# A change to a kernel

A Trainium2 kernel in Tile for eight cores. Each change is traced through the code before it is run; then its result is given, and at the end why.

## The inputs

From the reference program:

~~~python
D_MODEL = 1024
BATCH = 1
SEQ = 2048
DEPTH = 1
D_MIX = D_MODEL
S5_WIDTH = D_MIX // 4
S5_GROUP = 16
S5_GROUPS = S5_WIDTH // S5_GROUP
S5_STATE = 64
S5_MIN_DECAY = 1e-4
GLA_WIDTH = D_MIX // 2
GLA_HEADS = 4
GLA_DV = GLA_WIDTH // GLA_HEADS
GLA_DK = GLA_DV // 2
GLA_KEY_WIDTH = GLA_HEADS * GLA_DK
GLA_GATE_RANK = 16
GLA_TAU = 16.0
GLA_CHUNK = 64
LRU_WIDTH = D_MIX - S5_WIDTH - GLA_WIDTH
LRU_BLOCKS = 8
LRU_BLOCK = LRU_WIDTH // LRU_BLOCKS
LRU_CONV = 4
LRU_C = 8.0
D_FF = 4 * D_MODEL
DEEPNORM_ALPHA = (2 * DEPTH) ** 0.25
DEEPNORM_BETA = (8 * DEPTH) ** -0.25
LN_EPS = 1e-5
RMS_EPS = 1e-6
SPLIT_SIZES = (S5_WIDTH, GLA_KEY_WIDTH, GLA_KEY_WIDTH, GLA_WIDTH, GLA_WIDTH,
               GLA_GATE_RANK, LRU_WIDTH, LRU_WIDTH)
D_IN = sum(SPLIT_SIZES)
kernel_name = 'hymba_style_s5_gla_rglru_deepnorm'
_first_inputs = setup_float32
_narrow_inputs = setup_float32
~~~

## The kernel

This version passes the check below. Parts that the changes do not touch are left out, as marked.

~~~python
import math
from contextlib import ExitStack
import numpy as np
import concourse.bass as bass
import concourse.tile as tile
from concourse import mybir
from concourse.masks import make_identity
from concourse.replica_groups import get_cc_xor_peer_info
F32 = mybir.dt.float32
BF16 = mybir.dt.bfloat16
ALU = mybir.AluOpType
ACTF = mybir.ActivationFunctionType
# ... lines 13 to 19 left out
GROUP = [list(range(8))]
# ... lines 21 to 46 left out
def kernel(tc: tile.TileContext, ins: dict, outs: list) -> None:
    nc = tc.nc
    out = outs[0]
    V, A, G, T = nc.vector, nc.scalar, nc.gpsimd, nc.tensor
    act = A.activation
    pid = nc.sync.partition_id()
    gpid = G.partition_id()
    tbl = nc.inline_tensor(_pid_table(), name="pid_tbl")
    crow = nc.inline_tensor(_const_row(), name="const_row")
    with ExitStack() as es:
        W = es.enter_context(tc.sbuf_pool(name="wts", bufs=1))
        psp = es.enter_context(tc.psum_pool(name="ps", bufs=1))
        P = es.enter_context(tc.sbuf_pool(name="persist", bufs=1))
        bst = ExitStack()
        S = bst.enter_context(tc.sbuf_pool(name="stageB", bufs=1))
        es.enter_context(tc.manual_schedule(engines={ENG.PE, ENG.Activation, ENG.DVE, ENG.SP, ENG.Pool}))
# ... lines 63 to 66 left out
        def t1(shape, name, dt=BF16):
            return S.tile(shape, dt, name=name, tag="t1", bufs=10)
        def t2(shape, name, dt=F32):
            return S.tile(shape, dt, name=name, tag="t2", bufs=14)
        def t4(shape, name, dt=F32):
            return S.tile(shape, dt, name=name, tag="t4", bufs=4)
# ... lines 73 to 76 left out
        x_own = t4([128, 2, 1024], "x_own", BF16)
        xv = ins["x"][0, :, :]
        for t in range(2):
            nc.sync.dma_start(out=x_own[:, t, :], in_=xv[bass.ds(pid * 256 + t * 128, 128), :])
        x_halo = t2([3, 1024], "x_halo", BF16)
        nc.sync.dma_start(out=x_halo[:], in_=xv[bass.ds(((pid + 7) % 8) * 256 + 253, 3), :])
        ldw(1792, 2064)
        ptb = P.tile([128, 32], F32, name="ptb")
        nc.sync.dma_start(out=ptb[:], in_=tbl[bass.ds(pid, 1), :].to_broadcast([128, 32]))
# ... lines 86 to 99 left out
        nc.sync.dma_start(out=prawb[0:8, :], in_=ins["ln1_g"][0].rearrange("(a b) -> a b", a=8))
        nc.sync.dma_start(out=prawb[8:16, :], in_=ins["ln1_b"][0].rearrange("(a b) -> a b", a=8))
        wglu = S.tile([128, 2, 256], BF16, name="wglu")
        nc.sync.dma_start(out=wglu[:], in_=ins["s5_w_glu"][0].rearrange("(k p) c -> p k c", p=128))
        ctb = S.tile([128, 2, 32], F32, name="ctb")
        bb = S.tile([128, 2, 32], F32, name="bb")
# ... lines 106 to 112 stand in the diff
        selp = S.tile([128, 4, 320], BF16, name="selp")
        dm = S.tile([128, 4, 16], F32, name="dm")
        dm1 = S.tile([128, 4, 16], F32, name="dm1")
        dm2 = S.tile([128, 4, 16], F32, name="dm2")
        mask = P.tile([128, 128], F32, name="mask")
        for tl in (ctb, bb, czp, bbz, blk):
            V.memset(tl[:], 0.0)
        V.memset(pkA[:, 193:224], 0.0)
# ... lines 121 to 126 left out
        col = lambda ap: ap.unsqueeze(1)
        lamc = [S.tile([128, 1], BF16, name=f"lamc{i}") for i in range(4)]
        cst_t = S.tile([128, 80], F32, name="cst")
        cst = cst_t[:]
        nc.scalar.dma_start(out=lamc[2][:], in_=ins["s5_log_dt"][0].unsqueeze(1).to_broadcast([2, 64]))
        nc.scalar.dma_start(out=lamc[0][:], in_=col(ins["s5_lambda_re"][0].rearrange("g p -> (g p)")))
        nc.scalar.dma_start(out=lamc[1][:], in_=col(ins["s5_lambda_im"][0].rearrange("g p -> (g p)")))
        nc.scalar.dma_start(out=cst, in_=crow[0:1, :].to_broadcast([128, 80]))
        ident = P.tile([128, 128], BF16, name="ident")
        make_identity(nc, ident[:])
# ... lines 137 to 139 left out
        G.dma_start(out=praw1[0:8, :], in_=ins["ln_in_g"][:].rearrange("(a b) -> a b", a=8))
        G.dma_start(out=praw1[8:16, :], in_=ins["ln_in_b"][:].rearrange("(a b) -> a b", a=8))
# ... lines 142 to 147 left out
        def prow(r, n, key):
            src = ins[key][:]
            f = src[0] if len(src.shape) == 2 else src[0].rearrange("a b -> (a b)")
            G.dma_start(out=praw[r:r + n, :], in_=f.rearrange("(a b) -> a b", a=n))
        prow(0, 8, "lru_conv_w")
        prow(8, 2, "lru_conv_b")
        prow(10, 2, "lru_lambda")
        gzT = S.tile([17, 256], BF16, name="gzT")
        V.memset(gzT[:], 1.0)
        pay = P.tile([128, 152], F32, name="pay")
        V.memset(pay[:, 150:152], 0.0)
        for b in range(4):
            V.tensor_copy(out=selp[32 * b:32 * b + 32, b, 96 + 32 * b:128 + 32 * b],
                          in_=ident[32 * b:32 * b + 32, 32 * b:32 * b + 32])
        warm = ps([128, 512], "warm")
        def keep_warm(n):
            for i in range(n):
                T.matmul(warm[:, 128 * (i % 4):128 * (i % 4) + 128], lhsT=ident[:], rhs=ident[:], start=True, stop=True, skip_group_check=True)
        keep_warm(44)
        def ln_a(src_halves, n, pool, nm, eps):
# ... lines 168 to 173 left out
            V.tensor_scalar(out=ve[:n], in0=mv[:n, 1:2], scalar1=eps, scalar2=None, op0=ALU.add)
# ... lines 175 to 177 left out
        xh = t4([128, 2, 1024], "xh", BF16)
# ... lines 179 to 186 left out
        dtc, lr, li, lrdt, thq, thr, thn, dcol = [sc1() for _ in range(8)]
        f1, f2, f3, f4, f5, f6, fre, fim = [sc1() for _ in range(8)]
        A.preload_act_table_set("exp_and_others")
        act(out=dtc, in_=lamc[2][:], func=ACTF.Exp)
        hs_ = S.tile([3, 6], F32, name="hs_")
        xhj = t2([3, 1024], "xhj", BF16)
        act(out=xhj[:], in_=x_halo[:], func=ACTF.Copy, accum_out=hs_[:, 0:1])
        st0 = ln_a([x_own[:, 0, 0:512], x_own[:, 0, 512:1024]], 128, S, "in0", LN_EPS)
        V.tensor_scalar(out=lr, in0=lamc[0][:], scalar1=-1e-4, scalar2=None, op0=ALU.min)
        V.tensor_mul(out=lrdt, in0=lr, in1=dtc)
        V.tensor_scalar(out=thq, in0=lamc[1][:], scalar1=dtc, scalar2=1.0 / (2 * math.pi), op0=ALU.mult, op1=ALU.mult)
        mg = S.tile([128, 80], F32, name="mg")
        act(out=mg[:], in_=cst, func=ACTF.Exp, scale=lrdt)
        A.preload_act_table_set("silu_and_others")
        st1_ = S.tile([128, 2, 6], F32, name="st_in1")
        V.bn_stats(out=st1_[:, 0, :], in_=x_own[:, 1, 0:512])
        V.tensor_scalar(out=thr, in0=thq, scalar1=MAGIC, scalar2=MAGIC, op0=ALU.add, op1=ALU.subtract)
        ln_x(0, *st0)
        G.tensor_scalar(out=hs_[:, 1:2], in0=hs_[:, 0:1], scalar1=-1.0 / 1024.0, scalar2=None, op0=ALU.mult)
        G.dma_start(out=wgu[0:16, :], in_=ins["gla_w_gate_up"][0])
        G.dma_start(out=wgu[16:17, :], in_=ins["gla_b_gate"][:])
        act(out=xhj[:], in_=x_halo[:], func=ACTF.Square, bias=hs_[:, 1:2], accum_out=hs_[:, 2:3])
        V.bn_stats(out=st1_[:, 1, :], in_=x_own[:, 1, 512:1024])
        V.tensor_sub(out=thn, in0=thq, in1=thr)
        mv1 = S.tile([128, 2], F32, name="mv_in1")
        V.bn_aggr(out=mv1[:], in_=st1_[:])
        ph = S.tile([128, 2, 80], F32, name="ph")
        phr = S.tile([128, 2, 80], F32, name="phr")
        V.tensor_scalar(out=ph[:, 0], in0=cst, scalar1=thn, scalar2=None, op0=ALU.mult)
        ve1 = S.tile([128, 1], F32, name="ve_in1")
        V.tensor_scalar(out=ve1[:], in0=mv1[:, 1:2], scalar1=LN_EPS, scalar2=None, op0=ALU.add)
        rs1 = S.tile([128, 1], F32, name="rs_in1")
        G.tensor_tensor(out=rs1[:], in0=ve1[:], in1=cm05[:, 0:1], op=ALU.pow)
        V.tensor_scalar(out=ph[:, 1], in0=cst, scalar1=thn, scalar2=0.25, op0=ALU.mult, op1=ALU.add)
        V.tensor_scalar(out=phr[:], in0=ph[:], scalar1=MAGIC, scalar2=MAGIC, op0=ALU.add, op1=ALU.subtract)
        G.tensor_scalar(out=hs_[:, 3:4], in0=hs_[:, 2:3], scalar1=1.0 / 1024.0, scalar2=LN_EPS, op0=ALU.mult, op1=ALU.add)
        G.tensor_tensor(out=hs_[:, 4:5], in0=hs_[:, 3:4], in1=cm05[0:3, 0:1], op=ALU.pow)
        sc = S.tile([128, 2, 80], F32, name="sc")
        xhh = t2([3, 1024], "xhh", BF16)
        G.dma_start(out=lamc[3][:], in_=ins["s5_d"][0].unsqueeze(0).to_broadcast([4, 32]))
# ... lines 227 to 232 stand in the diff
        ct_ps = ps([128, 2, 16], "ct_ps", BF16)
        PT1 = P.tile([128, 16], F32, name="PT1")
        V.tensor_copy(out=PT1[:], in_=pt1_ps[:])
        ln_x(1, mv1, rs1)
        V.tensor_sub(out=ph[:], in0=ph[:], in1=phr[:])
        act(out=sc[:], in_=ph[:], func=ACTF.Sin, scale=TWO_PI)
# ... lines 239 to 241 left out
        for t in range(2):
            for k in range(8):
                T.transpose(hp[k // 4][:, k % 4, t * 128:(t + 1) * 128], xh[:, t, k * 128:(k + 1) * 128], ident[:])
            if t == 0:
                keep_warm(22)
        for k in range(4):
            V.tensor_scalar(out=hT[:, k, :], in0=hp[0][:, k, :], scalar1=PT1[:, k:k + 1],
                            scalar2=PT1[:, 8 + k:9 + k], op0=ALU.mult, op1=ALU.add)
            act(out=hT[:, 4 + k, :], in_=hp[1][:, k, :], func=ACTF.Identity,
                scale=PT1[:, 4 + k:5 + k], bias=PT1[:, 12 + k:13 + k])
        for i in range(2):
            T.transpose(ct_ps[:, i], craw[:, i, :], ident[0:16, 0:16])
        V.tensor_scalar(out=xhh[:], in0=x_halo[:], scalar1=hs_[:, 1:2], scalar2=hs_[:, 4:5], op0=ALU.add, op1=ALU.mult)
        for g in range(2):
            V.tensor_copy(out=ctb[64 * g:64 * g + 64, :, 16 * g:16 * g + 16], in_=ct_ps[64 * g:64 * g + 64])
        def zT(dst, c0, m, rhs):
            for k in (0, 4, 1, 5, 2, 6, 3, 7):
                T.matmul(dst, lhsT=win[:, k, c0:c0 + m], rhs=rhs(k), start=(k == 0), stop=(k == 7),
                         skip_group_check=True)
        own = lambda k: hT[:, k, :]
        gz_ps = ps([128, 512], "gz_ps")
        zT(gz_ps[0:16, 0:256], 1792, 16, own)
        ptp = ps([128, 16], "ptp", BF16)
        T.transpose(ptp[:], praw[:], ident[0:16, 0:16])
        hph = ps([128, 8, 4], "hph", BF16)
        for k in range(8):
            T.transpose(hph[:, k, 0:3], xhh[:, k * 128:(k + 1) * 128], ident[0:3, 0:3])
# ... lines 269 to 271 left out
        for c in range(2):
            zT(xb_ps[:, c, :], 1808 + 128 * c, 128, own)
        PT = P.tile([128, 16], F32, name="PT")
        V.tensor_copy(out=PT[:], in_=ptp[:])
        spl = S.tile([128, 5, 2], F32, name="spl")
        lam = PT[:, 10:12]
        act(out=spl[:, 0], in_=lam, func=ACTF.Abs)
        act(out=spl[:, 0], in_=spl[:, 0], func=ACTF.Exp, scale=-1.0)
        act(out=spl[:, 0], in_=spl[:, 0], func=ACTF.Ln, bias=1.0)
        xb = t2([128, 2, 260], "xb", BF16)
        act(out=xb[:, :, 4:260], in_=xb_ps[:], func=ACTF.Copy)
        s9 = S.tile([128, 2, 9], F32, name="s9")
        V.tensor_mul(out=s9[:], in0=sc[:, :, 0:9], in1=mg[:, 0:9].unsqueeze(1).to_broadcast([128, 2, 9]))
        are, aim = s9[:, 1, 5:6], s9[:, 0, 5:6]
        V.tensor_mul(out=f1, in0=lamc[1][:], in1=lamc[1][:])
        V.tensor_scalar(out=f2, in0=are, scalar1=-1.0, scalar2=None, op0=ALU.add)
        V.scalar_tensor_tensor(out=f1, in0=lr, scalar=lr, in1=f1, op0=ALU.mult, op1=ALU.add)
        V.tensor_mul(out=f3, in0=aim, in1=lamc[1][:])
        V.reciprocal(out=f1, in_=f1)
        V.tensor_mul(out=f5, in0=f2, in1=lamc[1][:])
        V.scalar_tensor_tensor(out=f4, in0=f2, scalar=lr, in1=f3, op0=ALU.mult, op1=ALU.add)
        V.scalar_tensor_tensor(out=f6, in0=aim, scalar=lr, in1=f5, op0=ALU.mult, op1=ALU.subtract)
        hh1 = S.tile([128, 8, 3], F32, name="hh1")
        V.tensor_tensor(out=hh1[:], in0=hph[:, :, 0:3], in1=PT1[:, 0:8].unsqueeze(2).to_broadcast([128, 8, 3]), op=ALU.mult)
        V.tensor_tensor(out=hTh[:], in0=hh1[:], in1=PT1[:, 8:16].unsqueeze(2).to_broadcast([128, 8, 3]), op=ALU.add)
        V.tensor_mul(out=fre, in0=f4, in1=f1)
        V.tensor_mul(out=fim, in0=f6, in1=f1)
        lg_ps = ps([128, 2, 256], "lg_ps")
        for c in range(2):
            T.matmul(lg_ps[:, c, :], lhsT=wgu[:, c * 128:(c + 1) * 128], rhs=gzT[:], start=True, stop=True,
                     skip_group_check=True)
        for c in range(2):
            zT(gz_ps[:, 256 + 4 * c:259 + 4 * c], 1808 + 128 * c, 128, lambda k: hTh[:, k, :])
        lab = t2([128, 2, 256], "lab")
        act(out=lab[:], in_=lg_ps[:], func=ACTF.Abs)
        act(out=lab[:], in_=lab[:], func=ACTF.Exp, scale=-1.0)
        dg = t2([128, 8, 128], "dg", BF16)
        for h in range(2):
            G.tensor_tensor(out=dg[:, 4 * h:4 * h + 4], in0=ident[:].unsqueeze(1).to_broadcast([128, 4, 128]),
                            in1=PT[:, 4 * h:4 * h + 4].unsqueeze(2).to_broadcast([128, 4, 128]), op=ALU.mult)
        hb = S.tile([128, 4], F32, name="hb")
        G.tensor_scalar(out=hb[:], in0=PT[:, 12:16], scalar1=0.5, scalar2=None, op0=ALU.mult)
        wrbd = S.tile([128, 2, 2, 128], BF16, name="wrbd")
        for i in range(2):
            G.tensor_tensor(out=wrbd[:, i].rearrange("p t (q j) -> p t q j", q=4),
                            in0=wrr[:, i].unsqueeze(2).to_broadcast([128, 2, 4, 32]),
                            in1=blk[:].rearrange("p (q j) -> p q j", q=4).unsqueeze(1).to_broadcast([128, 2, 4, 32]), op=ALU.mult)
        G.tensor_copy(out=pkAb[:, 256:384].rearrange("p (i n) -> p i n", i=2), in_=sc[:, :, 9:73])
        G.tensor_copy(out=pkA[:, 192:193], in_=mg[:, 10:11])
        bt = S.tile([128, 2, 16], F32, name="bt")
        V.tensor_scalar(out=bt[:, 0], in0=braw[:, 1], scalar1=fim, scalar2=None, op0=ALU.mult)
        V.tensor_scalar(out=bt[:, 1], in0=braw[:, 0], scalar1=fim, scalar2=None, op0=ALU.mult)
        for g in range(2):
            r = slice(64 * g, 64 * g + 64)
            V.scalar_tensor_tensor(out=bb[r, 0, 16 * g:16 * g + 16], in0=braw[r, 0], scalar=fre[r], in1=bt[r, 0], op0=ALU.mult, op1=ALU.subtract)
            V.scalar_tensor_tensor(out=bb[r, 1, 16 * g:16 * g + 16], in0=braw[r, 1], scalar=fre[r], in1=bt[r, 1], op0=ALU.mult, op1=ALU.add)
        ep = t2([128, 4, 4, 32], "ep")
        cp = t4([128, 4, 5, 32], "cp")
        def outer(eng, dst, vec, pw, n):
            eng.tensor_tensor(out=dst, in0=vec.unsqueeze(1).to_broadcast([128, n, 32]),
                              in1=pw.unsqueeze(2).to_broadcast([128, n, 32]), op=ALU.mult)
# ... lines 333 to 338 left out
        V.tensor_scalar(out=xb[:, :, 1:4], in0=gz_ps[:, 256:264].rearrange("p (c f) -> p c f", c=2)[:, :, 0:3],
                        scalar1=ptb[:, 24:25], scalar2=None, op0=ALU.mult)
        V.tensor_sub(out=ezv[0], in0=ep[:, 0], in1=ep[:, 1])
        V.tensor_mul(out=pkA[:, 193:223].rearrange("p (i n) -> p i n", i=2)[:, :, 0:7], in0=sc[:, :, 73:80],
                     in1=mg[:, 73:80].unsqueeze(1).to_broadcast([128, 2, 7]))
        V.tensor_add(out=ezv[1], in0=ep[:, 2], in1=ep[:, 3])
        xc_ps = ps([128, 2, 256], "xc_ps")
        for c in range(2):
            for kk in range(4):
                T.matmul(xc_ps[:, c, :], lhsT=dg[:, 2 * kk + c], rhs=xb[:, c, 1 + kk:257 + kk], start=(kk == 0), stop=(kk == 3),
                         skip_group_check=True)
        et_ps = ps([128, 2, 128], "et_ps", BF16)
        for i in range(2):
            T.transpose(et_ps[:, i], ez[:, i], ident[:])
# ... lines 353 to 355 left out
        xcb = t1([128, 2, 256], "xcb")
        for c in range(2):
            V.tensor_scalar(out=xcb[:, c], in0=xc_ps[:, c], scalar1=PT[:, 8 + c:9 + c], scalar2=None, op0=ALU.add)
        nctb = S.tile([128, 2, 32], F32, name="nctb")
        G.tensor_scalar(out=nctb[:], in0=ctb[:], scalar1=-1.0, scalar2=None, op0=ALU.mult)
        czv = [czp[:, i, 96:256].rearrange("p (j c) -> p j c", j=5) for i in range(2)]
# ... lines 362 to 372 stand in the diff
        G.tensor_scalar(out=spl[:, 2], in0=spl[:, 1], scalar1=4.0, scalar2=None, op0=ALU.mult)
        G.tensor_scalar(out=spl[:, 3], in0=spl[:, 1], scalar1=-4.0, scalar2=None, op0=ALU.mult)
        lmn = t2([128, 2, 256], "lmn")
        V.scalar_tensor_tensor(out=lmn[:], in0=lg_ps[:], scalar=0.0, in1=lab[:], op0=ALU.min, op1=ALU.subtract)
        bc = t2([128, 512], "bc")
        V.tensor_tensor_scan(out=bc[:], data0=ones_seg[:].rearrange("p a b -> p (a b)"),
                             data1=lmn[:].rearrange("p a b -> p (a b)"), initial=0.0, op0=ALU.mult, op1=ALU.add)
        k_ps = lps([128, 2, 256], "k_ps")
        u_ps = ps([128, 2, 256], "u_ps")
        zT(u_ps[:, 0, :], 0, 128, own)
        g_ps = [ps([128, 2, 256], f"g_ps{i}") for i in range(2)]
        for i in range(2):
            for c in range(2):
                T.matmul(g_ps[i][:, c, :], lhsT=wrbd[:, i, c, :], rhs=xcb[:, c, :], start=True, stop=True, skip_group_check=True)
        zT(u_ps[:, 1, :], 128, 128, own)
        for c in range(2):
            zT(k_ps[:, c, :], 512 + 128 * c, 128, own)
        v_sb = t2([128, 2, 512], "v_sb", BF16)
        vps = [lps([128, 512], f"vps{t}") for t in range(2)]
        def vmm(t, ks=range(8)):
            for k in ks:
                T.matmul(vps[t][:], lhsT=hT[:, k, t * 128:(t + 1) * 128], rhs=win[:, k, 768:1280], start=(k == 0), stop=(k == 7))
        u_sb = t1([128, 2, 64, 4], "u_sb")
        th = t4([128, 2, 2, 256], "th")
        sth = S.tile([128, 2], F32, name="sth")
        for c in range(2):
            act(out=th[:, 0, c, :], in_=g_ps[0][:, c, :], func=ACTF.Tanh, scale=0.5, bias=hb[:, c:c + 1], accum_out=sth[:, c:c + 1])
        for c in range(2):
            act(out=th[:, 1, c, :], in_=g_ps[1][:, c, :], func=ACTF.Tanh, scale=0.5, bias=hb[:, 2 + c:3 + c])
        act(out=u_sb[:].rearrange("p a n j -> p a (n j)"), in_=u_ps[:], func=ACTF.Copy)
        eb = t2([128, 512], "eb")
        enb = t2([128, 512], "enb")
        act(out=enb[:], in_=bc[:], func=ACTF.Exp, scale=-1.0 / 16.0)
        act(out=eb[:], in_=bc[:], func=ACTF.Exp, scale=1.0 / 16.0)
        uc = t1([128, 8, 64], "uc")
        uc_ps = ps([128, 8, 64], "uc_ps")
        for a in range(8):
            c, b = a // 4, a % 4
            for j in range(4):
                s0 = 96 + 32 * b - 32 * j
                T.matmul(uc_ps[:, a, :], lhsT=selp[:, b, s0:s0 + 128], rhs=u_sb[:, c, :, j], start=(j == 0), stop=(j == 3),
                         skip_group_check=True)
        a_l = t2([128, 2, 256], "a_l")
        tq = t2([128, 2, 256], "tq")
        for c in range(2):
# ... lines 418 to 428 stand in the diff
        for i in range(2):
            for j in range(4):
                T.matmul(t_ps[:], lhsT=bbz[:, i, 96 - 32 * j:224 - 32 * j], rhs=czp[:, i, 96 - 32 * j:224 - 32 * j],
                         start=(n == 0), stop=(n == 7), skip_group_check=True)
                n += 1
        eT = lambda i, a: gpAb[:, a, 128 * i:128 * i + 128]
        w_ps = [ps([128, 8, 64], f"w_ps{i}") for i in range(2)]
        wb = t2([128, 2, 8, 64], "wb", BF16)
        for i in range(2):
            for a in range(8):
                T.matmul(w_ps[i][:, a, :], lhsT=eT(i, a), rhs=uc[:, a, :], start=True, stop=True, skip_group_check=True)
# ... lines 440 to 442 left out
        for c in range(2):
            act(out=tq[:, c, :], in_=th[:, 0, c, :], func=ACTF.Tanh, scale=spl[:, 2, c:c + 1], bias=spl[:, 2, c:c + 1])
        a2 = t2([128, 2, 256], "a2")
        gx = t2([128, 2, 256], "gx")
        V.scalar_tensor_tensor(out=gx[:], in0=th[:, 1], scalar=1.0, in1=xcb[:], op0=ALU.add, op1=ALU.mult)
        ke = t1([128, 4, 2, 64], "ke")
        V.tensor_tensor(out=ke[:].rearrange("p a b c -> p (a b c)"), in0=k_ps[:].rearrange("p a b -> p (a b)"), in1=enb[:], op=ALU.mult)
        ebl = S.tile([128, 4, 2], F32, name="ebl")
        wk = S.tile([128, 4, 2], F32, name="wk")
        wq = S.tile([128, 4, 2], F32, name="wq")
        dtl = P.tile([128, 2, 2], F32, name="dtl")
        V.tensor_copy(out=ebl[:].rearrange("p a b -> p (a b)"), in_=eb[:].rearrange("p (a b) -> p a b", b=64)[:, :, 63])
# ... lines 455 to 475 stand in the diff
        vmm(0, range(4, 8))
        kr_ps = ps([128, 2, 2, 128], "kr_ps", BF16)
        for p in range(2):
            for t in range(2):
                T.transpose(kr_ps[:, p, t, :], kp[:, 2 * p + t].rearrange("p a b -> p (a b)"), ident[:])
        vmm(1)
        q_ps = lps([128, 2, 256], "q_ps")
        zT(q_ps[:, 0, :], 256, 128, own)
        A.preload_act_table_set("sqrt_and_others")
        rt = t4([128, 4, 8, 64], "rt", BF16)
# ... lines 486 to 499 stand in the diff
            V.tensor_tensor_scan(out=gg[:, i].rearrange("p a b -> p (a b)"), data0=mag4[:].rearrange("p a b -> p (a b)"),
                                 data1=rt[:, 2 * i].rearrange("p a b -> p (a b)"), initial=0.0, op0=ALU.mult, op1=ALU.add)
        V.scalar_tensor_tensor(out=tq[:], in0=a2[:], scalar=1.0, in1=tq[:], op0=ALU.add, op1=ALU.mult)
        act(out=tq[:], in_=tq[:], func=ACTF.Sqrt, scale=(0.5 / ALPHA) ** 2)
        kr = t1([128, 2, 2, 128], "kr")
# ... lines 505 to 519 stand in the diff
                p, b = h // 2, 64 * (h % 2)
                T.matmul(st_ps[b:b + 64, t, p, :], lhsT=kr[:, p, t, b:b + 64], rhs=v_sb[:, t, h * 128:(h + 1) * 128],
                         start=True, stop=True, skip_group_check=True)
        zT(q_ps[:, 1, :], 384, 128, own)
        S128 = P.tile([128, 2, 128], F32, name="S128")
        act(out=S128[:], in_=st_ps[:, 0], func=ACTF.Copy)
        A.preload_act_table_set("gelu_apprx_tanh_and_others")
        hl = t2([128, 2, 256], "hl")
        for c in range(2):
            V.tensor_tensor_scan(out=hl[:, c, :], data0=a_l[:, c, :], data1=gx[:, c, :], initial=0.0, op0=ALU.mult, op1=ALU.add)
        pay_b = pay[:, 0:128].bitcast(BF16).rearrange("p (a e) -> p a e", a=2)
        for p in range(2):
            V.scalar_tensor_tensor(out=pay_b[:, p, :], in0=S128[:, p, :], scalar=dtl[:, p, 1:2], in1=st_ps[:, 1, p, :],
                                   op0=ALU.mult, op1=ALU.add)
        fs = S.tile([128, 4, 8], F32, name="fs")
        V.tensor_mul(out=fs[:, 0:2], in0=gg[:, :, :, 63], in1=cs[:, :, 63].unsqueeze(1).to_broadcast([128, 2, 8]))
        V.tensor_mul(out=fs[:, 2:4], in0=gg[:, :, :, 63], in1=sn[:, :, 63].unsqueeze(1).to_broadcast([128, 2, 8]))
# ... lines 537 to 551 stand in the diff
        act(out=PTB[:], in_=ptb_ps[:, 0:17], func=ACTF.Copy)
        ng = P.tile([128, 1], F32, name="ng")
        V.tensor_scalar(out=ng[:], in0=PTB[:, 16:17], scalar1=0.5 / ALPHA, scalar2=None, op0=ALU.mult)
# ... lines 555 to 570 stand in the diff
        def ld_w1(g):
            for hh in range(2):
                c0 = g * 1024 + hh * 512
                nc.sync.dma_start(out=w1[g][:, :, hh * 512:(hh + 1) * 512], in_=w1v[:, :, c0:c0 + 512])
        for g in range(3):
            ld_w1(g)
        sr = t2([128, 2, 512], "sr", BF16)
        tr = t4([128, 2, 512], "tr")
# ... lines 579 to 596 stand in the diff
        scm = t2([128, 2, 4, 128], "scm", BF16)
        s_ps = [ps([128, 4, 128], f"s_ps{par}") for par in range(2)]
        for par in range(2):
            b = 64 * par
            for pt in range(4):
                T.matmul(s_ps[par][:, pt, 0:64], lhsT=ke[b:b + 64, pt].rearrange("p a b -> p (a b)"), rhs=qe[b:b + 64, pt, 0, :],
# ... lines 603 to 633 stand in the diff
                for p in range(2):
# ... lines 635 to 640 stand in the diff
        G.tensor_tensor(out=tw[:, 0], in0=gre, in1=scW[:, 1], op=ALU.mult)
        G.tensor_tensor(out=tw[:, 1], in0=gim, in1=scW[:, 0], op=ALU.mult)
        G.tensor_tensor(out=tw[:, 2], in0=gim, in1=scW[:, 1], op=ALU.mult)
        G.tensor_tensor(out=tw[:, 0], in0=tw[:, 0], in1=tw[:, 1], op=ALU.subtract)
        G.tensor_tensor(out=tw[:, 3], in0=gre, in1=scW[:, 0], op=ALU.mult)
        G.tensor_tensor(out=tw[:, 2], in0=tw[:, 2], in1=tw[:, 3], op=ALU.add)
        gS = [gat[:, q, 0:128].bitcast(BF16).rearrange("p (a e) -> p a e", a=2) for q in range(8)]
# ... lines 648 to 657 stand in the diff
        yT = P.tile([128, 8, 256], BF16, name="yT")
        hc = S.tile([128, 2, 8], F32, name="hc")
        hcb = S.tile([128, 3, 8], BF16, name="hcb")
        hbc = lambda i: hcb[:, i].unsqueeze(2).to_broadcast([128, 8, 64])
        sMi, sMr = gpBb[:, :, 448:512], gpBb[:, :, 512:576]
        hx = t4([128, 4, 8, 64], "hx", BF16)
        V.tensor_reduce(out=hc[:, 0], in_=tw[:, 0], axis=AXX, op=ALU.add)
        V.tensor_copy(out=hcb[:, 0], in_=hc[:, 0])
        sb0 = t1([128, 2, 2, 128], "sb0")
        act(out=sb0[:, 0], in_=sp_ps[:], func=ACTF.Copy)
        for p in range(2):
            V.scalar_tensor_tensor(out=sb0[:, 1, p], in0=sp_ps[:, p], scalar=dtl[:, p, 0:1], in1=S128[:, p],
                                   op0=ALU.mult, op1=ALU.add)
        V.tensor_reduce(out=hc[:, 1], in_=tw[:, 2], axis=AXX, op=ALU.add)
        V.tensor_scalar(out=hcb[:, 2], in0=hc[:, 1], scalar1=-1.0, scalar2=None, op0=ALU.mult)
        V.tensor_copy(out=hcb[:, 1], in_=hc[:, 1])
        G.tensor_tensor(out=hx[:, 3], in0=sMi, in1=hbc(0), op=ALU.mult)
# ... lines 675 to 691 stand in the diff
        rr = S.tile([128, 8], F32, name="rr")
        pieces = [(h % 2, t, h // 2, h) for t in range(2) for h in range(4)]
# ... lines 694 to 699 stand in the diff
        for i, cc_ in ((0, 0), (1, 0), (2, 1), (3, 1)):
            for a in range(8):
                T.matmul(y_ps[:, a, :], lhsT=cz(cc_, a), rhs=hx[:, i, a, :], start=False, stop=(i == 3),
                         skip_group_check=True)
        yc = t1([128, 8, 64], "yc")
        act(out=yc[:], in_=y_ps[:], func=ACTF.Gelu_apprx_tanh)
        yg = t2([128, 2, 4, 128], "yg", BF16)
        def ygated(t):
            for ix, (par, t_, p, h) in enumerate(pieces):
                if t_ == t:
                    V.scalar_tensor_tensor(out=yg[:, t, h, :], in0=o_ps[par][:, t, p, :], scalar=rr[:, ix:ix + 1],
                                           in1=sr[:, t, h * 128:(h + 1) * 128], op0=ALU.mult, op1=ALU.mult)
        ygated(0)
        for c in range(2):
            V.scalar_tensor_tensor(out=yT[:, 6 + c, :], in0=ag[:, c, :], scalar=lc[:, c:c + 1], in1=hg[:, c, :],
                                   op0=ALU.mult, op1=ALU.add)
        ygated(1)
        mx = [[None, None], [None, None]]
        def wo_first(t, n):
            for kk in range(4):
                k = 4 * n + kk
                T.matmul(mx[t][n][:, kk * 128:(kk + 1) * 128], lhsT=hT[:, k, t * 128:(t + 1) * 128], rhs=ident[:],
                         start=(kk == 0), stop=False, skip_group_check=True)
        def wo(t, n, ks, last):
            for k in ks:
                T.matmul(mx[t][n][:], lhsT=yT[:, k, t * 128:(t + 1) * 128], rhs=wout[:, k, n * 512:(n + 1) * 512],
                         start=False, stop=(last and k == ks[-1]), skip_group_check=True)
# ... lines 727 to 733 left out
        for c in range(2):
            for j in range(4):
                for b in range(4):
                    s0 = 96 + 32 * j - 32 * b
                    T.matmul(ys_ps[:, c, :, j], lhsT=selp[:, j, s0:s0 + 128], rhs=yc[:, 4 * c + b, :], start=(b == 0), stop=(b == 3),
                             skip_group_check=True)
        ysT = t1([128, 2, 256], "ysT")
        act(out=ysT[:], in_=ys_ps[:].rearrange("p a n j -> p a (n j)"), func=ACTF.Copy)
        def ygT(t):
            for h in range(4):
                T.transpose(yg_ps[:, h, t * 128:(t + 1) * 128], yg[:, t, h, :], ident[:])
            act(out=yT[:, 2:6, t * 128:(t + 1) * 128], in_=yg_ps[:, :, t * 128:(t + 1) * 128], func=ACTF.Copy, scale=ng[:])
        ygT(0)
        wo_first(1, 0)
        for m in range(2):
            for k in range(2):
                T.matmul(gl_ps[:, m, :], lhsT=wglu[:, k, m * 128:(m + 1) * 128], rhs=ysT[:, k, :], start=(k == 0), stop=(k == 1),
                         skip_group_check=True)
        tg = t2([128, 2, 256], "tg", BF16)
        act(out=tg[:], in_=gl_ps[:], func=ACTF.Tanh, scale=0.5)
# ... lines 754 to 756 left out
        V.tensor_scalar(out=tg[:], in0=tg[:], scalar1=0.5 / ALPHA, scalar2=0.5 / ALPHA, op0=ALU.mult, op1=ALU.add)
        V.tensor_mul(out=yT[:, 0:2, :], in0=tg[:], in1=ysT[:])
# ... lines 759 to 761 left out
        bst.close()
        M = es.enter_context(tc.sbuf_pool(name="mlp", bufs=1, reuse_waits="tile"))
# ... lines 764 to 780 left out
        def w1mm(f_ps, g, r0, r1):
            for m in range(2):
                c_ = (2 * g + m) * 128
                for k in (0, 4, 1, 5, 2, 6, 3, 7):
                    T.matmul(f_ps[:, m, r0:r1], lhsT=w1[c_ // 1024][:, k, c_ % 1024:c_ % 1024 + 128], rhs=h1T[:, k, r0:r1],
                             start=(k == 0), stop=(k == 7), skip_group_check=True)
        def fin(f_ps, g):
            rl = M.tile([128, 2, 256], BF16, name="rl", tag="rl", bufs=3)
            act(out=rl[:], in_=f_ps[:], func=ACTF.Relu, scale=ALPHA ** -0.5)
# ... lines 790 to 795 left out
        def l1_norm(t):
# ... lines 797 to 799 left out
            V.tensor_scalar(out=ve[:], in0=mv[:, 1:2], scalar1=LN_EPS / ALPHA ** 2, scalar2=None, op0=ALU.add)
# ... lines 801 to 806 left out
            act(out=xm[:, t, 512:1024], in_=mx[t][1][:], func=ACTF.Identity, scale=rs[:], bias=nb[:])
        def l1_T(t):
            for i in range(2):
                for k in range(4):
                    T.transpose(h1p[t][i][:, k, :], xm[:, t, (4 * i + k) * 128:(4 * i + k + 1) * 128], ident[:])
        def l1_evac(t):
            for k in range(4):
                r = slice(t * 128, (t + 1) * 128)
                V.tensor_scalar(out=h1T[:, k, r], in0=h1p[t][0][:, k, :], scalar1=PTB[:, k:k + 1], scalar2=PTB[:, 8 + k:9 + k],
                                op0=ALU.mult, op1=ALU.add)
                act(out=h1T[:, 4 + k, r], in_=h1p[t][1][:, k, :], func=ACTF.Identity, scale=PTB[:, 4 + k:5 + k],
# ... lines 818 to 848 left out
        def to_rank0(cc, sem, t, n):
            dst = every[t][:, n]
            src = yo[:, t, n * 512:(n + 1) * 512]
            for arm in tc.SwitchCoreId([ENG.Pool, ENG.SP], n=128):
                rank = arm.logical % 8
                if rank == 0:
                    cc.wait_entry_barrier(synchronizes=[dst])
                    cc.wait_inc(sem, sum(bin(peer(arm, r).peer_dma_mask).count("1") for r in range(1, 8)), acquire=[dst])
                    cols = slice(n * 512, (n + 1) * 512)
                    nc.sync.dma_start(out=ov[t][:, 0, cols], in_=src)
                    nc.sync.dma_start(out=ov[t][:, 1:8, cols], in_=dst[:, 1:8, :])
                else:
                    p = peer(arm, rank)
                    cc.remote_dma(dst[:, rank], src, remote_sem=sem, pid=p.peer_pid, routing_id=p.peer_routing_id,
                                  dma_engine_mask=p.peer_dma_mask)
        with tc.collective(replica_groups=GROUP, shared_outs=[every[0][:], every[1][:]], sems=4) as cc:
            for t in range(2):
# ... lines 866 to 868 left out
                for i, (c0, w) in enumerate(parts):
                    for kk in range(w // 128):
                        k = c0 // 128 + kk
                        T.matmul(fx[i][:, kk * 128:(kk + 1) * 128], lhsT=h1T[:, k, t * 128:(t + 1) * 128], rhs=ident[:],
                                 start=(kk == 0), stop=False, skip_group_check=True)
                    for k in range(32):
                        T.matmul(fx[i][:], lhsT=fT[:, k, t * 128:(t + 1) * 128], rhs=w2[k // 4][:, k % 4, c0:c0 + w],
                                 start=False, stop=(k == 31), skip_group_check=True)
# ... lines 877 to 881 left out
                V.tensor_scalar(out=ve[:], in0=mv[:, 1:2], scalar1=LN_EPS / ALPHA ** 2, scalar2=None, op0=ALU.add)
# ... lines 883 to 887 left out
                V.scalar_tensor_tensor(out=yo[:, t, 0:512], in0=yf[:, t], scalar=rs[:], in1=g2b[:, 1, 0:512],
                                       op0=ALU.mult, op1=ALU.add)
                for i, (c0, w) in enumerate(parts):
                    if i:
                        act(out=xo[:, t, c0 - 512:c0 - 512 + w], in_=fx[i][:], func=ACTF.Identity, scale=rs[:], bias=nb[:])
                to_rank0(cc, cc.sems[2 * t], t, 0)
                V.tensor_mul(out=xo[:, t], in0=xo[:, t], in1=g2b[:, 0, 512:1024])
                V.tensor_add(out=yo[:, t, 512:1024], in0=xo[:, t], in1=g2b[:, 1, 512:1024])
                to_rank0(cc, cc.sems[2 * t + 1], t, 1)
~~~

## The check

Each version is built for the chip and then run in the instruction-level simulator with its race detector on. The run must end, and the outputs must be finite and agree with the reference within bounds. A version can fail by a data race, a semaphore race, a deadlock, NaN or inf, wrong values, a read of memory that it has not written, or a refusal by the build. The simulator fills memory that was never written with NaN and refuses most reads of bytes that still belong to an earlier tile. Tile gives a tile its slot at its first write; tiles of one tag take their slots in the order in which the code first writes them, while other ready work may be reordered; a deadlock over slots is found when the kernel is built. The race detector takes semaphore waits and drains, with what follows from them, as order. Queue order serves between TensorE's matmuls and transposes, except in the row-tile case below; on another engine it does not order a compute instruction's write after an earlier compute instruction's read, whatever the distance. It also counts as data races, when nothing orders them, two engines on one PSUM bank and 32-partition quadrant, reads included; two matmuls from different row tiles of one tiling mode into one bank and quadrant; and two Pool instructions in which different Q7 cores both read or both write the same 16 partitions, the cores being counted from each operand's start partition. A wait on an engine's compute instruction covers its earlier compute instructions. Most reads of SBUF or PSUM bytes last written under another tensor's name are refused, padding included.

## Change 1, to the kernel above

~~~diff
--- before.py
+++ after.py
@@ -106,7 +106,7 @@
         czp = S.tile([128, 2, 256], BF16, name="czp")
         bbz = S.tile([128, 2, 224], BF16, name="bbz")
         pkA = S.tile([128, 224], F32, name="pkA")
-        pkB = S.tile([128, 288], F32, name="pkB")
+        pkB = S.tile([128, 292], F32, name="pkB")
         pkAb, pkBb = pkA[:].bitcast(BF16), pkB[:].bitcast(BF16)
         blk = S.tile([128, 128], BF16, name="blk")
         ones_seg = t2([128, 8, 64], "ones_seg")
@@ -227,6 +227,14 @@
         G.affine_select(out=mask[:], in_=mask[:], compare_op=ALU.is_ge, fill=0.0, base=0,
                         pattern=[[1, 128]], channel_multiplier=-1)
         G.memset(mask[0:64, 64:128], 1.0)
+        gpA = S.tile([128, 8, 224], F32, name="gpA")
+        gpB = S.tile([128, 8, 292], F32, name="gpB")
+        gat = S.tile([128, 8, 152], F32, name="gat")
+        cx = ExitStack()
+        cc = cx.enter_context(tc.collective(replica_groups=GROUP, shared_outs=[gpA[:], gpB[:], gat[:]], sems=3))
+        def gather(i, dst, src):
+            inc = cc.remote_dma_broadcast_einops(dst, src, remote_sem=cc.sems[i], repeat="R p f -> S p R f")
+            cc.wait_inc(cc.sems[i], inc, acquire=[dst])
         pt1_ps = ps([128, 16], "pt1_ps", BF16)
         T.transpose(pt1_ps[:], praw1[:], ident[0:16, 0:16])
         keep_warm(24)
@@ -362,11 +370,7 @@
         outer(G, cp[:, 0], ctb[:, 0], s9[:, 1, 4:9], 5)
         outer(G, cp[:, 1], ctb[:, 1], s9[:, 0, 4:9], 5)
         G.tensor_tensor(out=czv[0], in0=cp[:, 0], in1=cp[:, 1], op=ALU.subtract)
-        gpA = S.tile([128, 8, 224], F32, name="gpA")
-        with tc.collective(replica_groups=GROUP, shared_outs=[gpA[:]], sems=1) as cc:
-            (recv,) = cc.sems
-            inc = cc.remote_dma_broadcast_einops(gpA[:], pkA[:], remote_sem=recv, repeat="R p f -> S p R f")
-            cc.wait_inc(recv, inc, acquire=[gpA[:]])
+        gather(0, gpA[:], pkA[:])
         gpAb = gpA[:].rearrange("p a f -> p (a f)").bitcast(BF16).rearrange("p (a f) -> p a f", a=8)
         G.tensor_scalar(out=spl[:, 1], in0=lam, scalar1=-1.0, scalar2=0.0, op0=ALU.mult, op1=ALU.max)
         G.tensor_tensor(out=spl[:, 1], in0=spl[:, 1], in1=spl[:, 0], op=ALU.add)
@@ -418,11 +422,15 @@
             act(out=a_l[:, c, :], in_=th[:, 0, c, :], func=ACTF.Exp, scale=spl[:, 3, c:c + 1], bias=spl[:, 3, c:c + 1])
         G.tensor_scalar(out=spl[:, 4], in0=sth[:], scalar1=256.0, scalar2=None, op0=ALU.add)
         G.tensor_tensor(out=spl[:, 4], in0=spl[:, 4], in1=spl[:, 3], op=ALU.mult)
-        act(out=pay[:, 130:132], in_=spl[:, 4], func=ACTF.Exp)
+        act(out=pkB[:, 290:292], in_=spl[:, 4], func=ACTF.Exp)
         outer(G, cp[:, 2], nctb[:, 0], s9[:, 0, 4:9], 5)
         outer(G, cp[:, 3], ctb[:, 1], s9[:, 1, 4:9], 5)
         G.tensor_tensor(out=czv[1], in0=cp[:, 2], in1=cp[:, 3], op=ALU.subtract)
         G.tensor_copy(out=bbz[:, :, 96:128], in_=bb[:])
+        G.tensor_copy(out=pkBb[:, 0:320].rearrange("p (i w) -> p i w", i=2), in_=czp[:, :, 96:256])
+        G.tensor_tensor(out=pkBb[:, 448:576].rearrange("p (i n) -> p i n", i=2), in0=sc[:, :, 9:73],
+                        in1=mg[:, 9:73].unsqueeze(1).to_broadcast([128, 2, 64]), op=ALU.mult)
+        G.tensor_copy(out=dcol, in_=lamc[3][:])
         act(out=uc[:], in_=uc_ps[:], func=ACTF.Copy)
         t_ps = ps([128, 128], "t_ps")
         n = 0
@@ -455,21 +463,20 @@
         V.tensor_mul(out=wk[:, :, 0], in0=ebl[:, :, 0], in1=ebl[:, :, 1])
         V.tensor_copy(out=wk[:, :, 1], in_=ebl[:, :, 1])
         V.tensor_mul(out=dtl[:].rearrange("p a b -> p (a b)"), in0=ebl[:, :, 0], in1=ebl[:, :, 1])
-        V.tensor_mul(out=pay[:, 128:130], in0=dtl[:, :, 0], in1=dtl[:, :, 1])
+        V.tensor_mul(out=pkB[:, 288:290], in0=dtl[:, :, 0], in1=dtl[:, :, 1])
         acum = t2([128, 2, 256], "acum")
         for c in range(2):
             V.tensor_tensor_scan(out=acum[:, c, :], data0=a_l[:, c, :], data1=a_l[:, c, :], initial=1.0, op0=ALU.mult, op1=ALU.min)
         kp = t1([128, 4, 2, 64], "kp")
         G.tensor_tensor(out=kp[:].rearrange("p a b c -> p (a b) c"), in0=ke[:].rearrange("p a b c -> p (a b) c"),
                         in1=wk[:].rearrange("p a b -> p (a b)").unsqueeze(2).to_broadcast([128, 8, 64]), op=ALU.mult)
-        G.tensor_tensor(out=a2[:], in0=a_l[:], in1=a_l[:], op=ALU.mult)
-        G.tensor_copy(out=pkBb[:, 0:320].rearrange("p (i w) -> p i w", i=2), in_=czp[:, :, 96:256])
-        G.tensor_tensor(out=pkBb[:, 448:576].rearrange("p (i n) -> p i n", i=2), in0=sc[:, :, 9:73],
-                        in1=mg[:, 9:73].unsqueeze(1).to_broadcast([128, 2, 64]), op=ALU.mult)
-        G.tensor_copy(out=dcol, in_=lamc[3][:])
         mag4 = t2([128, 8, 64], "mag4")
         G.tensor_copy(out=mag4[:], in_=gpA[:, :, 192:193].to_broadcast([128, 8, 64]))
         G.memset(mag4[:, :, 0:1], 0.0)
+        V.scalar_tensor_tensor(out=pkBb[:, 320:448], in0=ident[:], scalar=dcol, in1=t_ps[:], op0=ALU.mult, op1=ALU.add)
+        gather(1, gpB[:], pkB[:])
+        G.tensor_tensor(out=a2[:], in0=a_l[:], in1=a_l[:], op=ALU.mult)
+        gpBb = gpB[:].rearrange("p a f -> p (a f)").bitcast(BF16).rearrange("p (a f) -> p a f", a=8)
         sn, cs = gpAb[:, :, 256:320], gpAb[:, :, 320:384]
         cz = lambda i, a: gpBb[:, a, 160 * i + 32:160 * i + 160]
         tz = lambda a: gpBb[:, a, 320:448]
@@ -486,14 +493,7 @@
         G.tensor_tensor(out=rt[:, 3], in0=wb[:, 0], in1=sn, op=ALU.mult)
         V.tensor_mul(out=rt[:, 0], in0=wb[:, 0], in1=cs)
         V.tensor_mul(out=rt[:, 1], in0=wb[:, 1], in1=sn)
-        V.scalar_tensor_tensor(out=pkBb[:, 320:448], in0=ident[:], scalar=dcol, in1=t_ps[:], op0=ALU.mult, op1=ALU.add)
         V.tensor_add(out=rt[:, 0], in0=rt[:, 0], in1=rt[:, 1])
-        gpB = S.tile([128, 8, 288], F32, name="gpB")
-        with tc.collective(replica_groups=GROUP, shared_outs=[gpB[:]], sems=1) as cc:
-            (recv,) = cc.sems
-            inc = cc.remote_dma_broadcast_einops(gpB[:], pkB[:], remote_sem=recv, repeat="R p f -> S p R f")
-            cc.wait_inc(recv, inc, acquire=[gpB[:]])
-        gpBb = gpB[:].rearrange("p a f -> p (a f)").bitcast(BF16).rearrange("p (a f) -> p a f", a=8)
         V.tensor_mul(out=rt[:, 2], in0=wb[:, 1], in1=cs)
         gg = t2([128, 2, 8, 64], "gg", BF16)
         def s5scan(i):
@@ -505,15 +505,21 @@
         act(out=kr[:].rearrange("p a b c -> p (a b c)"), in_=kr_ps[:].rearrange("p a b c -> p (a b c)"), func=ACTF.Copy)
         for t in range(2):
             act(out=v_sb[:, t, :], in_=vps[t][:], func=ACTF.Copy)
+        kx = t1([128, 4, 2, 64], "kx")
+        G.tensor_tensor(out=kx[:, :, 0, :], in0=ke[:, :, 0, :],
+                        in1=ebl[:, :, 0:1].to_broadcast([128, 4, 64]), op=ALU.mult)
+        G.tensor_copy(out=kx[:, :, 1, :], in_=ke[:, :, 1, :])
+        G.memset(wq[:, :, 0], 1.0)
+        G.tensor_copy(out=wq[:, :, 1], in_=ebl[:, :, 0])
         G.tensor_tensor(out=gx[:], in0=tq[:], in1=gx[:], op=ALU.mult)
         s5scan(0)
-        gdc = S.tile([128, 8, 4], F32, name="gdc")
-        with tc.collective(replica_groups=GROUP, shared_outs=[gdc[:]], sems=1) as cc:
-            (recv,) = cc.sems
-            inc = cc.remote_dma_broadcast_einops(gdc[:], pay[:, 128:132], remote_sem=recv, repeat="R p f -> S p R f")
-            cc.wait_inc(recv, inc, acquire=[gdc[:]])
         V.tensor_sub(out=rt[:, 2], in0=rt[:, 2], in1=rt[:, 3])
         s5scan(1)
+        scW = S.tile([128, 2, 8, 8], F32, name="scW")
+        for i in range(2):
+            G.tensor_copy(out=scW[:, i], in_=gpA[:, :, bass.ds(200 + 15 * i - gpid, 8)])
+        rt2 = t4([128, 4, 8, 64], "rt2", BF16)
+        G.tensor_tensor(out=rt2[:, 2], in0=gg[:, 1], in1=cs, op=ALU.mult)
         st_ps = ps([128, 2, 2, 128], "st_ps")
         for t in range(2):
             for h in range(4):
@@ -537,15 +543,6 @@
         V.tensor_copy(out=pay[:, 132:134], in_=hl[:, :, 255])
         V.tensor_sub(out=pay[:, 134:142], in0=fs[:, 0], in1=fs[:, 3])
         V.tensor_add(out=pay[:, 142:150], in0=fs[:, 1], in1=fs[:, 2])
-        kx = t1([128, 4, 2, 64], "kx")
-        G.tensor_tensor(out=kx[:, :, 0, :], in0=ke[:, :, 0, :],
-                        in1=ebl[:, :, 0:1].to_broadcast([128, 4, 64]), op=ALU.mult)
-        G.tensor_copy(out=kx[:, :, 1, :], in_=ke[:, :, 1, :])
-        G.memset(wq[:, :, 0], 1.0)
-        G.tensor_copy(out=wq[:, :, 1], in_=ebl[:, :, 0])
-        scW = S.tile([128, 2, 8, 8], F32, name="scW")
-        for i in range(2):
-            G.tensor_copy(out=scW[:, i], in_=gpA[:, :, bass.ds(200 + 15 * i - gpid, 8)])
         ptb_ps = ps([128, 18], "ptb_ps", BF16)
         T.transpose(ptb_ps[:, 0:17], prawb[:], ident[0:17, 0:17])
         PTB = P.tile([128, 17], F32, name="PTB")
@@ -555,16 +552,10 @@
         qe = t1([128, 4, 2, 64], "qe")
         V.scalar_tensor_tensor(out=qe[:].rearrange("p a b c -> p (a b c)"), in0=q_ps[:].rearrange("p a b -> p (a b)"),
                                scalar=0.125, in1=eb[:], op0=ALU.mult, op1=ALU.mult)
-        gat = S.tile([128, 8, 152], F32, name="gat")
-        with tc.collective(replica_groups=GROUP, shared_outs=[gat[:]], sems=1) as cc:
-            (recv,) = cc.sems
-            inc = cc.remote_dma_broadcast_einops(gat[:], pay[:], remote_sem=recv, repeat="R p f -> S p R f")
-            cc.wait_inc(recv, inc, acquire=[gat[:]])
+        gather(2, gat[:], pay[:])
+        cx.close()
         wout = W.tile([128, 8, 1024], BF16, name="wout")
         G.tensor_copy(out=wout[0:1, 0, 0:2], in_=pay[0:1, 134:136])
-        rt2 = t4([128, 4, 8, 64], "rt2", BF16)
-        G.tensor_tensor(out=rt2[:, 2], in0=gg[:, 1], in1=cs, op=ALU.mult)
-        G.tensor_tensor(out=rt2[:, 3], in0=gg[:, 0], in1=sn, op=ALU.mult)
         nc.sync.dma_start(out=wout[:], in_=ins["w_out"][0].rearrange("(k p) c -> p k c", p=128))
         w1 = [W.tile([128, 8, 1024], BF16, name=f"w1_{g}") for g in range(3)]
         w1v = ins["mlp_w1"][0].rearrange("(k p) c -> p k c", p=128)
@@ -579,18 +570,14 @@
         rps = [ps([128, 512], f"rps{t}") for t in range(2)]
         lg2 = ps([128, 2, 256], "lg2")
         glg = t2([128, 2, 256], "glg")
-        def rmm(t):
-            for k in range(8):
+        def rmm(t, ks):
+            for k in ks:
                 T.matmul(rps[t][:], lhsT=hT[:, k, t * 128:(t + 1) * 128], rhs=win[:, k, 1280:1792], start=(k == 0), stop=(k == 7))
-            act(out=tr[:, t], in_=rps[t][:], func=ACTF.Tanh, scale=0.5)
-        rmm(0)
-        for c in range(2):
-            zT(lg2[:, c, :], 2064 + 128 * c, 128, own)
-        act(out=glg[:], in_=lg2[:], func=ACTF.Gelu_apprx_tanh)
-        rmm(1)
+        rmm(0, range(8))
+        act(out=tr[:, 0], in_=rps[0][:], func=ACTF.Tanh, scale=0.5)
+        G.tensor_tensor(out=rt2[:, 3], in0=gg[:, 0], in1=sn, op=ALU.mult)
         hg = t2([128, 2, 256], "hg")
         ag = t2([128, 2, 256], "ag")
-        G.tensor_tensor(out=ag[:], in0=acum[:], in1=glg[:], op=ALU.mult)
         qp = t1([128, 4, 2, 64], "qp")
         G.tensor_tensor(out=qp[:].rearrange("p a b c -> p (a b) c"), in0=qe[:].rearrange("p a b c -> p (a b) c"),
                         in1=wq[:].rearrange("p a b -> p (a b)").unsqueeze(2).to_broadcast([128, 8, 64]), op=ALU.mult)
@@ -603,31 +590,26 @@
                          start=True, stop=True, skip_group_check=True)
                 T.matmul(s_ps[par][:, pt, 64:128], lhsT=kx[b:b + 64, pt].rearrange("p a b -> p (a b)"), rhs=qe[b:b + 64, pt, 1, :],
                          start=True, stop=True, skip_group_check=True)
-        gd = gdc[:].rearrange("p q f -> p f q")
+        for c in range(2):
+            zT(lg2[:, c, :], 2064 + 128 * c, 128, own)
+        gd = gpB[:, :, 288:292].rearrange("p q f -> p f q")
         mq = ptb[:, 8:16].unsqueeze(1).to_broadcast([128, 4, 8])
         nq = ptb[:, 16:24].unsqueeze(1).to_broadcast([128, 4, 8])
+        wc = S.tile([128, 4, 8], F32, name="wc")
+        hs = t2([128, 2, 8, 64], "hs", BF16)
         V.tensor_mul(out=dm[:, :, 0:8], in0=gd, in1=mq)
+        V.tensor_mul(out=rt2[:, 0], in0=gg[:, 0], in1=cs)
         V.tensor_add(out=dm[:, :, 0:8], in0=dm[:, :, 0:8], in1=nq)
+        V.tensor_mul(out=rt2[:, 1], in0=gg[:, 1], in1=sn)
         V.tensor_mul(out=dm1[:, :, 0:8], in0=dm[:, :, 1:9], in1=dm[:, :, 2:10])
+        V.tensor_sub(out=hs[:, 0], in0=rt2[:, 0], in1=rt2[:, 1])
         V.tensor_mul(out=dm2[:, :, 0:8], in0=dm1[:, :, 0:8], in1=dm1[:, :, 2:10])
-        wc = S.tile([128, 4, 8], F32, name="wc")
+        V.tensor_add(out=hs[:, 1], in0=rt2[:, 2], in1=rt2[:, 3])
         V.tensor_mul(out=wc[:], in0=dm2[:, :, 0:8], in1=dm2[:, :, 4:12])
         V.tensor_mul(out=wc[:], in0=wc[:], in1=mq)
-        hs = t2([128, 2, 8, 64], "hs", BF16)
-        V.tensor_mul(out=rt2[:, 0], in0=gg[:, 0], in1=cs)
-        V.tensor_mul(out=rt2[:, 1], in0=gg[:, 1], in1=sn)
-        V.tensor_sub(out=hs[:, 0], in0=rt2[:, 0], in1=rt2[:, 1])
-        V.tensor_add(out=hs[:, 1], in0=rt2[:, 2], in1=rt2[:, 3])
-        V.scalar_tensor_tensor(out=sr[:, 0], in0=tr[:, 0], scalar=1.0, in1=rps[0][:], op0=ALU.add, op1=ALU.mult)
         for par in range(2):
             V.tensor_tensor(out=scm[:, par], in0=s_ps[par][:], in1=mask[:].unsqueeze(1).to_broadcast([128, 4, 128]), op=ALU.mult)
         y_ps = lps([128, 8, 64], "y_ps")
-        for a in range(8):
-            T.matmul(y_ps[:, a, :], lhsT=tz(a), rhs=uc[:, a, :], start=(a == 0), stop=False, skip_group_check=True)
-        for a in range(8):
-            for i in range(2):
-                T.matmul(y_ps[:, a, 1:64], lhsT=cz(i, a), rhs=hs[:, i, a, 0:63], start=False, stop=False,
-                         skip_group_check=True)
         o_ps = [lps([128, 2, 2, 128], f"o_ps{i}") for i in range(2)]
         for par in range(2):
             for t in range(2):
@@ -635,6 +617,12 @@
                     h = 2 * p + par
                     T.matmul(o_ps[par][:, t, p, :], lhsT=scm[:, par, 2 * p + t, :], rhs=v_sb[:, t, h * 128:(h + 1) * 128],
                              start=(t == 0 and p == 0), stop=False, skip_group_check=True)
+        for a in range(8):
+            T.matmul(y_ps[:, a, :], lhsT=tz(a), rhs=uc[:, a, :], start=(a == 0), stop=False, skip_group_check=True)
+        for a in range(8):
+            for i in range(2):
+                T.matmul(y_ps[:, a, 1:64], lhsT=cz(i, a), rhs=hs[:, i, a, 0:63], start=False, stop=False,
+                         skip_group_check=True)
         tw = t1([128, 4, 8, 8], "tw", F32)
         gre = gat[:, :, 134:142].rearrange("p q a -> p a q")
         gim = gat[:, :, 142:150].rearrange("p q a -> p a q")
@@ -648,10 +636,11 @@
         gsc = t4([128, 7, 2, 128], "gsc", BF16)
         for q in range(7):
             for p in range(2):
-                if p == 1:
+                if p == 1 and q < 5:
                     act(out=gsc[:, q, p], in_=gS[q][:, p], func=ACTF.Copy, scale=wc[:, p, q:q + 1])
                 else:
                     V.tensor_scalar(out=gsc[:, q, p], in0=gS[q][:, p], scalar1=wc[:, p, q:q + 1], scalar2=None, op0=ALU.mult)
+        act(out=glg[:], in_=lg2[:], func=ACTF.Gelu_apprx_tanh)
         sp_ps = ps([128, 2, 128], "sp_ps")
         for q in range(7):
             T.matmul(sp_ps[:], lhsT=ident[:], rhs=gsc[:, q], start=(q == 0), stop=(q == 6))
@@ -675,17 +664,19 @@
         V.tensor_mul(out=hx[:, 0], in0=sMr, in1=hbc(0))
         V.tensor_mul(out=hx[:, 1], in0=sMi, in1=hbc(2))
         V.tensor_mul(out=hx[:, 2], in0=sMr, in1=hbc(1))
-        V.scalar_tensor_tensor(out=sr[:, 1], in0=tr[:, 1], scalar=1.0, in1=rps[1][:], op0=ALU.add, op1=ALU.mult)
         hcl = S.tile([128, 2, 8], F32, name="hcl")
         lc = S.tile([128, 2], F32, name="lc")
         V.tensor_mul(out=hcl[:], in0=gat[:, :, 132:134].rearrange("p q c -> p c q"), in1=wc[:, 2:4])
         V.tensor_reduce(out=lc[:], in_=hcl[:], axis=AXX, op=ALU.add)
+        rmm(1, range(4))
         for t in range(2):
             for par in range(2):
                 b = 64 * par
                 for p in range(2):
                     T.matmul(o_ps[par][:, t, p, :], lhsT=qp[b:b + 64, 2 * p + t].rearrange("p a b -> p (a b)"),
                              rhs=sb0[b:b + 64, t, p, :], start=False, stop=True, skip_group_check=True)
+        rmm(1, range(4, 8))
+        G.tensor_tensor(out=ag[:], in0=acum[:], in1=glg[:], op=ALU.mult)
         G.tensor_tensor(out=hg[:], in0=hl[:], in1=glg[:], op=ALU.mult)
         ss = S.tile([128, 8], F32, name="ss")
         sq = t2([128, 8, 128], "sq", BF16)
@@ -694,6 +685,9 @@
         for ix, (par, t, p, h) in enumerate(pieces):
             src = o_ps[par][:, t, p, :]
             act(out=sq[:, ix], in_=src, func=ACTF.Square, scale=128.0 ** -0.5, accum_out=ss[:, ix:ix + 1])
+        act(out=tr[:, 1], in_=rps[1][:], func=ACTF.Tanh, scale=0.5)
+        V.scalar_tensor_tensor(out=sr[:, 0], in0=tr[:, 0], scalar=1.0, in1=rps[0][:], op0=ALU.add, op1=ALU.mult)
+        V.scalar_tensor_tensor(out=sr[:, 1], in0=tr[:, 1], scalar=1.0, in1=rps[1][:], op0=ALU.add, op1=ALU.mult)
         for t in range(2):
             G.tensor_scalar(out=ss[:, 4 * t:4 * t + 4], in0=ss[:, 4 * t:4 * t + 4], scalar1=RMS_EPS, scalar2=None, op0=ALU.add)
             G.tensor_tensor(out=rr[:, 4 * t:4 * t + 4], in0=ss[:, 4 * t:4 * t + 4], in1=cm05[:, 0:4], op=ALU.pow)
~~~

### Trace

1. Hunks in order.
- 106: `pkB` grows from 288 to 292 fp32 columns.
- 227: `gpA`, `gpB` ([128, 8, 292]) and `gat` are created early. One collective is opened with `sems=3`, and a `gather` helper is defined.
- 362: the `gpA` exchange becomes `gather(0, ...)`.
- 418: the Exp of `spl[:, 4]` goes to `pkB[:, 290:292]` instead of `pay[:, 130:132]`; three Pool fills of `pkBb` and `dcol` come earlier.
- 455: the `dtl` product goes to `pkB[:, 288:290]` instead of `pay[:, 128:130]`; the `t_ps` addition and `gather(1, ...)` come earlier; `a2` is written after `mag4`.
- 486: the old `gpB` collective goes.
- 505 and 537: the `gdc` collective goes; `kx`, `wq`, `scW` and `rt2[:, 2]` move up.
- 555: `gather(2, gat[:], pay[:])`, then `cx.close()`.
- 579 to 694: `rmm` takes a k range; `rps[1]`, `lg2`, `glg`, `ag`, `sr`, `hs` and the `y_ps` matmuls move.

2. `pkB` coverage. In bf16 columns, `pkBb[:, 0:320]`, `[:, 320:448]` and `[:, 448:576]` fill fp32 columns 0 to 287. Columns 288:290 come from VectorE and 290:292 from ScalarE. All 292 are written in code before `gather(1, gpB[:], pkB[:])`. The row of 292 fp32 is 584 bf16, so `gpBb` splits evenly into 8 rows of 584. `cz` for i=1 ends at 160+160=320, `tz` ends at 448, and `sMr` ends at 576. The four extra columns are read only through `gd = gpB[:, :, 288:292]`, in the order dtl pair then decay pair, as `gdc` had them. This part is sound.

3. Do the sources of `gather(1)` wait on something behind it? Pool reaches it after `kp` and `mag4`. It needs the VectorE write of `pkBb[:, 320:448]`, which reads `t_ps` and `dcol`. `dcol` is a Pool copy issued earlier, in hunk 418. `t_ps` needs `bbz` and `czp`, both Pool writes that stand above it. Its matmuls come before the transposes of `kr_ps`. `mag4` needs `gather(0)`, earlier on the same queue. No cycle appears among these printed lines.

4. `pay` coverage, since two of its writers were redirected. The tile is `pay = P.tile([128, 152], F32, name="pay")`. Printed writers after the change:
- `V.memset(pay[:, 150:152], 0.0)`: columns 150, 151.
- `pay_b = pay[:, 0:128].bitcast(BF16)` as 2 by 128 bf16, for p=0 and p=1: 256 bf16, which is fp32 columns 0 to 127.
- `pay[:, 132:134]` from `hl`.
- `pay[:, 134:142]` and `pay[:, 142:150]` from `fs`.
The union is 0:128 and 132:152. Columns 128, 129, 130 and 131 have no printed writer: their two writers were `V.mul` into `pay[:, 128:130]` and `act` into `pay[:, 130:132]`, and both now name `pkB`.

5. Does anything read those four columns? `gather(2, gat[:], pay[:])` passes the whole tile, with `repeat="R p f -> S p R f"`, so f runs over all 152. Per partition 16 bytes, at offsets 512 to 527, are read by the remote DMA without having been written. In `gat` the consumers take `gat[:, q, 0:128]`, `132:134`, `134:142` and `142:150`. So 128:132 is never consumed, but the read by the broadcast itself takes place on every core.

6. Could a dead copy be harmless? The check names a read of memory that the version has not written as a failure in itself. The kernel also takes care elsewhere: columns 150:152 are cleared though no printed consumer reads `gat[:, :, 150:152]`, and `pkA[:, 193:224]` is cleared up to column 223, which the later write to `193:223` leaves alone. Both clears serve a whole-tile send. Nothing does the same for 128:132. Could a left-out line write them? None of the omitted spans can be quoted; the printed text shows the only two writers of those columns redirected, so the verdict stands on that.

7. Remaining places. Order on tag t4 is `x_own`, `xh`, `cp`, `th`, `rt`, `rt2`, `tr`, `gsc`, `hx`, as before, with four slots. `rt2` is now written sooner, but `xh` was last read in printed lines by the `hp` transposes, so a slot is free. On t1, `kx` still follows `kr` and precedes `qe`.

8. Tag t2 has 14 slots. The late order becomes `hl`, `hs`, `scm`, `glg`, `ag`, `hg`, `sq`, `sr`, `yg`, `tg`. At `tg` the tiles that may be live are about a dozen, counting `v_sb`, `acum`, `hl` and those above. No shortage is forced.

9. `hs[:, 1]` needs `rt2[:, 2]` and `rt2[:, 3]`. Both are Pool products issued above it; the first needs `gg[:, 1]`, made by `s5scan(1)` earlier on VectorE. The waits run one way.

10. PSUM: `rps[0]` now stays live until `sr[:, 0]`, which follows `rps[1]`'s matmuls and `sp_ps`. Between them come `s_ps` 0 and 1, `lg2`, `sp_ps` and `rps[1]`. Could the banks of `ps` run out? The definitions of `ps` and `lps` are left out, so their slot counts cannot be formed. `s_ps` is released by `scm`, before `sp_ps` is first written, and `lg2` by `glg`, so slots do come free meanwhile. No deadlock is shown.

11. Accumulation: `rmm(1, range(4))` starts with k == 0 and `rmm(1, range(4, 8))` stops at k == 7, with `o_ps` matmuls between. The Trainium skill's PSUM page states that a first matmul clears the bits only of its own bank and quadrants, so two live groups in separate banks do not disturb each other. `rps` and `o_ps` are separate full-bank tiles, so the split group adds up.

12. Semaphores: three gathers use `cc.sems[0]`, `[1]` and `[2]`, one increment stream each, waited on with its own `inc`. No wait is shared between transfers. The operands of the moved Pool instructions (`kx`, `wq`, `scW`, `rt2`, `gpA`, `gg` among them) are SBUF tiles, so no Pool access to PSUM is added.

13. Weighing: the one fault found on the printed lines is certain on every schedule. `gather(2, gat[:], pay[:])` sends columns 128:132 of `pay`, whose writers moved to `pkB`. The bank supply of step 10 is only a possible earlier fault. The columns hold NaN fill, but no arithmetic uses them, so the outputs would not show it. The forecast is a refused read of never-written memory at the third gather.

Verdict before the run: it reads memory that it has not written, or goes out of bounds (chance of passing: 5 in 100).

### Result

The version read memory that it had not written, or went out of bounds.

~~~text
concourse.bass_interp.WorkerFailure: Worker process crashed during simulation: 1 (exit code 1), 2 (exit code 1), 3 (exit code 1), 4 (exit code 1), 5 (exit code 1), 6 (exit code 1), 7 (exit code 1), 8 (exit code 1)
Worker 1 raised RuntimeError: Attempt to read data for sbuf tensor pay_200 (id: 39) accessed memory that's partially uninitialized
(The other workers' errors are in this exception's `raised`, and on stderr.)
~~~

## Trying a fix

Steps 4 and 5 found this. The message's `pay_200` is the tile `pay`; "partially uninitialized" fits columns 128:132 out of 152, read by `gather(2, gat[:], pay[:])`. All eight workers crashed; worker 1's text is shown. A clear beside that of 150:152 supplies the columns.

~~~diff
--- before.py
+++ after.py
@@ -156,4 +156,5 @@
         V.memset(gzT[:], 1.0)
         pay = P.tile([128, 152], F32, name="pay")
+        V.memset(pay[:, 128:132], 0.0)
         V.memset(pay[:, 150:152], 0.0)
         for b in range(4):
~~~

The clear completes the cover of `pay`: 0:128, 128:132, 132:150 and 150:152, all 152 columns. It takes no new tile and overlaps no other printed write, and `pkA` and `pkB` are already fully written before their sends. The remaining risk is a fault hidden behind the third gather: the moved `rps[1]` and `sr` work, or ordering in the shared collective. None is shown, so passing is likely. Chance of passing: 82 in 100.

The patched version passed the check.

The run confirms the clear as the missing writer, and nothing else in the change stopped the patched version, which was not run on a chip. It removes the refused read with one small VectorE write and gives up no part of the change. By the printed code no result uses the four columns, so the patch only quiets the check: the computed values stay the same. Packing `pay` and `gat` without the four dead columns would also do. The forecast says that `pkA` is "already fully written"; its columns 0:128 have no printed writer, so that rests on left-out lines.

## Why change 1 failed

The check's rule decides: most reads of memory that the version has not written are refused, and the send of the whole tile is such a read, whether or not a receiver uses the columns. In the passing kernel the `dtl` product and the Exp of `spl[:, 4]` filled them before the same send.

Only the checker objects. By the code a chip would carry stale bytes that no printed result uses (not run).

The trace in hindsight. Step 4 decided it by adding up the writers of `pay`, and step 5 tied the gap to the whole-tile send; the 16 bytes at offsets 512 to 527 recount correctly. Step 4 writes `V.mul` where the code has `V.tensor_mul`.

Step 6 left open whether an omitted line writes the columns; the message and the patched version's pass close that. The step misreads `pkA`, though. The write to `193:223` ends in `[:, :, 0:7]`, so it fills 193:200 and 208:215 and leaves 200:208 as well as 215:224 to the clear. That clear serves more than the send: `scW` reads eight columns of `gpA` from `200 + 15 * i - gpid`, cleared ones among them.

Step 10 could not form the PSUM slot counts because `ps` and `lps` are left out, and step 8 rested on a rough "about a dozen"; the patched version keeps both arrangements and builds, so neither is a deadlock. The moved instructions of steps 3, 9 and 12 also passed with it.

To carry over. When a change moves fields out of a packed send buffer but the transfer still sends the whole tile, add up the columns that the remaining writers cover; an unwritten gap is refused by the check even if no receiver uses it.
